# A change to a kernel

A Trainium2 kernel in raw Bass. Each change is traced through the code before it is run; then its result is given, and at the end why.

## The inputs

From the reference program:

~~~python
D_MODEL = 1024
BATCH = 1
SEQ = 256
DEPTH = 2
GRID_W = 64
N_MEM = 256
HEAD_DIM = 64
NORM_EPS = 1e-6
MEM_HEADS = 4
MEM_DIM = MEM_HEADS * HEAD_DIM
MIX_DIM = D_MODEL - MEM_DIM
NA_HEADS = MIX_DIM // HEAD_DIM
NA_WIN_H = 8
NA_WIN_W = 16
NA_QBLK_W = 16
NA_KBLK_W = NA_QBLK_W + NA_WIN_W
NA_IN = 3 * MIX_DIM + MEM_DIM
GLA_HEADS = 4
GLA_DK = MIX_DIM // 2 // GLA_HEADS
GLA_DV = MIX_DIM // GLA_HEADS
GLA_GATE_RANK = 16
GLA_TAU = 16.0
GLA_CHUNK = 64
GLA_IN = 2 * GLA_HEADS * GLA_DK + 2 * MIX_DIM + 2 * GLA_GATE_RANK + MEM_DIM
N_GROUPS = 4
EXPERTS_PER_GROUP = 8
N_EXPERTS = N_GROUPS * EXPERTS_PER_GROUP
TOP_K = 2
EXPERT_FF = 512
MOE_BLOCK = 256
N_NA_LAYERS = (DEPTH + 1) // 2
N_GLA_LAYERS = DEPTH // 2
kernel_name = "hybrid_na_gla_hmoe_encoder"
_drawn_inputs = setup_inputs
def setup_inputs(seed: int = 0) -> dict:
    key = jax.random.key(seed)
    ks = jax.random.split(key, 21)
    nrm = lambda k, shape, s: jax.random.normal(k, shape, jnp.float32) * s
    D = D_MODEL
    return {
        "x": nrm(ks[0], (BATCH, SEQ, D), 1.0),
        "mem": nrm(ks[1], (BATCH, N_MEM, D), 1.0),
        "mem_norm": 1.0 + nrm(ks[2], (D,), 0.02),
        "final_norm": 1.0 + nrm(ks[3], (D,), 0.02),
        "norm_mix": 1.0 + nrm(ks[4], (DEPTH, D), 0.02),
        "norm_ffn": 1.0 + nrm(ks[5], (DEPTH, D), 0.02),
        "w_mem_kv": nrm(ks[6], (DEPTH, D, 2 * MEM_DIM), D ** -0.5),
        "w_out": nrm(ks[7], (DEPTH, D, D), D ** -0.5),
        "na_w_in": nrm(ks[8], (N_NA_LAYERS, D, NA_IN), D ** -0.5),
        "na_rpb": nrm(ks[9], (N_NA_LAYERS, NA_HEADS, 2 * NA_WIN_H - 1, 2 * NA_WIN_W - 1), 0.1),
        "gla_w_in": nrm(ks[10], (N_GLA_LAYERS, D, GLA_IN), D ** -0.5),
        "gla_gate_up": nrm(ks[11], (N_GLA_LAYERS, 2, GLA_GATE_RANK, GLA_HEADS * GLA_DK), GLA_GATE_RANK ** -0.5),
        "gla_gate_bias": nrm(ks[12], (N_GLA_LAYERS, 2, GLA_HEADS * GLA_DK), 0.1),
        "gla_out_norm": 1.0 + nrm(ks[13], (N_GLA_LAYERS, GLA_DV), 0.02),
        "moe_w_group": nrm(ks[14], (DEPTH, D, N_GROUPS), D ** -0.5),
        "moe_b_group": nrm(ks[15], (DEPTH, N_GROUPS), 0.01),
        "moe_w_router": nrm(ks[16], (DEPTH, D, N_EXPERTS), D ** -0.5),
        "moe_b_router": nrm(ks[17], (DEPTH, N_EXPERTS), 0.01),
        "moe_w1": nrm(ks[18], (DEPTH, N_EXPERTS, D, EXPERT_FF), D ** -0.5),
        "moe_w3": nrm(ks[19], (DEPTH, N_EXPERTS, D, EXPERT_FF), D ** -0.5),
        "moe_w2": nrm(ks[20], (DEPTH, N_EXPERTS, EXPERT_FF, D), EXPERT_FF ** -0.5),
    }
def setup_inputs(seed=0):
    import zlib
    import numpy as np
    out = dict(_drawn_inputs(seed))
    spreads = {}
    factors = {'mem_norm': 8.0,
     'final_norm': 27.043,
     'moe_b_group': 29.672,
     'na_rpb': 4.206,
     'gla_gate_up': 4.6,
     'gla_gate_bias': 8.0,
     'gla_out_norm': 31.44,
     'moe_b_router': 8.0,
     'norm_ffn': 2.672}
    for name, (base, spread) in spreads.items():
        noise = np.random.default_rng([zlib.crc32(name.encode()), seed]).standard_normal(out[name].shape)
        drawn = base * np.exp(spread * noise) if base else spread * noise
        out[name] = __import__('jax').numpy.asarray(drawn.astype(out[name].dtype))
    for name, factor in factors.items():
        out[name] = (out[name] * factor).astype(out[name].dtype)
    return out
~~~

## The kernel

This version passes the check below. Parts that the changes do not touch are left out, as marked.

~~~python
from contextlib import ExitStack
import concourse.bass as bass
from concourse import mybir
F32 = mybir.dt.float32
I32 = mybir.dt.int32
ALU = mybir.AluOpType
ACT = mybir.ActivationFunctionType
AX_X = mybir.AxisListType.X
P = 128
D = 1024
T = 256
TT = T // P
KC = D // P
EPS = 1e-6
GRID = 64
DH = 64
MIX = 768
NPAIR = 6
MPAIR = 2
# ... lines 20 to 23 left out
NG, EG = 4, 8
NE = NG * EG
FF = 512
E4 = 4
CAP = 32
NQ = NE // E4
SELS = 2 * NQ + 2
FILLS = 12
SLOT = 4096
SLOTS = 10
XSLOTS = 8
PAIRS = NQ // 2
KV_AT = 3
ORDER = ((1, 2, 3, 4, 5, 7, 8, 0, 6, 9), (3, 9, 0, 1, 2, 7, 8, 4, 6, 5))
SLICED = [(0,)] + [()] * (NQ - 2) + [(2,)]
# ... lines 39 to 66 left out
def build(nc, x, mem, mem_norm, final_norm, norm_mix, norm_ffn, w_mem_kv, w_out, na_w_in, na_rpb, gla_w_in,
          gla_gate_up, gla_gate_bias, gla_out_norm, moe_w_group, moe_b_group, moe_w_router, moe_b_router,
          moe_w1, moe_w3, moe_w2, consts, out):
    with ExitStack() as ctx:
        def sb(name, shape, dt=F32):
            return ctx.enter_context(nc.sbuf_tensor(name, shape, dt))
        def sem(name):
            return ctx.enter_context(nc.semaphore(name))
# ... lines 75 to 79 left out
        gnorm = sb("gnorm", [P, DV])
        gup = sb("gup", [32, 2, HG * DK])
        gbias = sb("gbias", [DK, 2, HG])
        xres = sb("xres", [P, TT, D])
        xs = sb("xs", [P, TT, D])
        kTm1 = sb("kTm1", [P, MPAIR, T])
        vm1 = sb("vm1", [P, TT, MPAIR * P])
        st = sb("st", [P, 96])
        scrap = sb("scrap", [P, 2])
# ... lines 89 to 94 stand in the diff
            n = 1
            for v in dims:
                n *= v
            assert off + n <= base.shape[1]
            v = base[0:parts, off:off + n]
            if len(dims) == 1:
                return v
            names = "abcde"[:len(dims)]
            return v.rearrange(f"p ({' '.join(names)}) -> p {' '.join(names)}",
                               **{names[i]: dims[i] for i in range(1, len(dims))})
        ps = ctx.enter_context(nc.psum_tensor("ps", [P, 8, 512], F32))
# ... lines 106 to 142 left out
        ppos = cut(work, 0, TT, NE + E4)
# ... lines 144 to 146 left out
        selwT = cut(work, 672, TT, P)
# ... lines 148 to 151 left out
        yb = cut(work, 3488, D)
        lg = cut(work, 4512, TT, NG + NE)
        t4a = cut(work, 4600, TT, NG)
        goh = cut(work, 4608, TT, NG)
        gpen = cut(work, 4616, TT, NG)
        me = cut(work, 4624, TT, NE)
        oh1 = cut(work, 4688, TT, NE)
        oh2 = cut(work, 4752, TT, NE)
        t32a = cut(work, 4816, TT, NE)
        t32b = cut(work, 4880, TT, NE)
        msk = cut(work, 4944, TT, NE)
# ... lines 163 to 168 stand in the diff
        sqj = cut(ring, 5 * SLOT, 2 * D)
        def norm_src(i):
            return mem_tokens if i == 0 else xres
        s_x, s_mem, s_cst, s_rpb, s_small = sem("x_in"), sem("mem_in"), sem("const_in"), sem("rpb_in"), sem("small_in")
        s_gain = sem("gains_in")
# ... lines 174 to 179 stand in the diff
        ring_used = sem("ring_used")
        dchain = sem("dve_chain")
        sp_spare = sem("sp_spare")
# ... lines 183 to 189 stand in the diff
        n_hT = sem("normed")
        kv_mm = [sem(f"memkv_mm{i}") for i in range(2)]
        kv_cp = [sem(f"memkv_cp{i}") for i in range(2)]
# ... lines 193 to 222 left out
        rt_d = [sem(f"exp_in{i}") for i in range(2)]
        rt_e = [sem(f"exp_out{i}") for i in range(2)]
# ... lines 225 to 231 stand in the diff
                self.selT_mm = sem(f"selT_mm_{tag}")
                self.gathered = sem(f"gathered_{tag}")
                self.xsel_ready = sem(f"xsel_ready_{tag}")
                self.selwT_ready = sem(f"selwT_ready_{tag}")
                self.sig_done = sem(f"sigmoid_{tag}")
                self.silu = sem(f"silu_{tag}")
# ... lines 238 to 243 stand in the diff
        PRE0 = 10
        B1 = PRE0 + NQ * FILLS + 1
        PRE1 = B1 + 10
        def rows(w, c0, c1):
            return w.rearrange("(p k) n -> p k n", k=KC)[:, :, c0:c1]
# ... lines 249 to 254 left out
        kv_slot = ORDER[0][KV_AT * FILLS % SLOTS]
        kvw = [region(0, 0, 512, KC), region(kv_slot, 0, 512, KC)]
# ... lines 257 to 267 left out
        count = [0] * SLOTS
# ... lines 269 to 274 left out
        def expert_fills(l, n_fills, pre):
            slots, there = [], []
# ... lines 277 to 295 left out
        first, more = Quads("first"), Quads("more")
        class Main:
# ... lines 298 to 302 left out
            def used(self, pair, n):
                return self.pre + n
        class Extra:
# ... lines 306 to 310 left out
            def used(self, pair, n):
                return pair * (2 * FILLS) + (XSLOTS + n)
        more_in, more_used = [sem(f"more_in{i}") for i in range(XSLOTS)], sem("more_used")
        main = [Main(fills0, there0, PRE0), Main(fills1, there1, PRE1)]
        extra = Extra()
        def first_fill(l, g):
            return g * FILLS + (l == 0 and g >= KV_AT)
# ... lines 318 to 320 left out
        def rounds(eng, l):
            hi = eng.value_load(nround[0:1, l:l + 1], min_val=0, max_val=(l + 1) * (T // CAP - 1))
            return (eng.value_load(nround[0:1, 0:1], min_val=0, max_val=T // CAP - 1) if l else 0), hi
# ... lines 324 to 338 left out
        def _(sp):
            sp.dma_start(mem_tokens, mem[0].rearrange("(a p) d -> p a d", p=P)).then_inc(s_mem, 16)
            sp.dma_start(xres[:], x[0].rearrange("(a p) d -> p a d", p=P)).then_inc(s_x, 16)
            def free(l, n):
                if n < SLOTS:
                    sp.wait_ge(*(free0, free1)[l][main[l].slots[n]])
                else:
                    sp.wait_ge(ring_used, main[l].used(0, n - SLOTS + 1))
            def load(rn, slot, l, g, f, sliced):
                w, i = f // 4, f % 4
                whole = (w1v, w3v, w2v)[w][l]
                if w in sliced:
                    dst = slot_view(slot).rearrange("p (e n) -> p e n", e=E4)
                    src = whole[:, bass.ds(g * E4, E4), i * 1024:i * 1024 + 1024]
                else:
# ... lines 354 to 372 stand in the diff
                                for f in range(FILLS):
                                    n = s * FILLS + f
# ... lines 375 to 382 stand in the diff
            sp.dma_start(vmqw0, rows(win0, 2 * MIX, 3 * MIX + 256)).then_inc(ring_in[1], 16)
            for q in range(NPAIR // 2):
                for t in range(2):
                    c0 = t * MIX + q * 2 * P
                    sp.dma_start(qkw2[q][t], rows(win0, c0, c0 + 2 * P)).then_inc(ring_in[3 + q], 16)
                if q == 0:
                    for r in range(2):
                        for i in range(NA_DR):
                            src = bass.AP(tensor=na_rpb.tensor,
                                          offset=na_rpb.offset + (i + 5 - r) * RPB_W + 15 - (GRID - 1),
                                          ap=[[1, GRID], [RPB_H * RPB_W, 2 * NPAIR], [1, GRID]])
                            sp.dma_start(rpbt[64 * r:64 * r + 64, :, i, :], src).then_inc(s_rpb, 16)
            sp.dma_start(wow[0][1], wo_src[0][1]).then_inc(ring_in[6], 16)
            sp.wait_ge(s_gup0, 1)
            for dst, src in small_loads():
                sp.dma_start(dst, src).then_inc(s_small, 16)
            with nc.allow_non_contiguous_dma(reason="768 gate biases, feature on the partition"):
                for d in range(2):
                    sp.dma_start(gbias[:, d, :], gla_gate_bias[0, d].rearrange("(h p) -> p h", p=DK)).then_inc(s_small, 16)
            sp.wait_ge(ring_used, 1)
            sp.dma_start(wow[0][0], wo_src[0][0]).then_inc(ring_in[0], 16)
# ... lines 404 to 407 left out
            sp.wait_ge(ring_used, last_use(6))
            sp.dma_start(rw1, rows(win1, 3 * MIX, 3 * MIX + 288)).then_inc(ring_in[6], 16)
            sp.wait_ge(ring_used, max(last_use(3), last_use(9)))
            for t in range(2):
                for j in range(3):
                    slot = 3 if 3 * t + j < 4 else 9
                    for c0, w0, n in ((0, j * DK, DK), (DK, 3 * DK + 32 * j, 32)):
                        sp.dma_start(qkw1[t][j][:, :, c0:c0 + n],
                                     rows(win1, t * HG * DK + w0, t * HG * DK + w0 + n)).then_inc(ring_in[slot], 16)
            sp.wait_ge(ring_used, max(last_use(0), last_use(1), last_use(2)))
            sp.dma_start(vgw1, rows(win1, MIX, 3 * MIX)).then_inc(ring_in[0], 16)
            sp.wait_ge(ring_used, last_use(4))
            sp.dma_start(wow[1][1], wo_src[1][1]).then_inc(ring_in[4], 16)
# ... lines 421 to 426 stand in the diff
            nc.gpsimd.memset(gup[:], 0.0).then_inc(s_gup0, 1)
            pool.wait_ge(s_cst, 16)
            pool.wait_ge(s_rpb, 16 * 2 * NA_DR)
# ... lines 430 to 436 stand in the diff
            nc.gpsimd.memset(kc[:, 0, :, 0:1], 0.0).then_inc(resets, 1)
            nc.gpsimd.memset(kc[:, 1, :, CH - 1:CH], 0.0).then_inc(resets, 1)
        @block.tensor
        def _(pe):
            def arrived(a):
                pe.wait_ge(*a)
            def keep_warm(n, bank):
                for _ in range(n):
                    pe.matmul(ps[:, bank, :], ident, cst[:, 0:512], start=True, stop=True)
# ... lines 446 to 449 left out
            def transposes(i, src):
                for a in range(TT):
                    pe.wait_ge(n_xs, TT * XS_NTH[i] + a + 1)
                    transpose_tile(i, src, a, NBANK[i][a])
            def mem_kv(l):
                w = kvw[l]
                if l == 0:
                    arrived(landed_kv0)
                else:
                    slot, there = main[0].fill(0, KV_AT * FILLS)
                    pe.wait_ge(ring_in[slot], there)
                for m in range(MPAIR):
                    for k in range(KC):
                        t = pe.matmul(ps[:, KVB[l], m * T:(m + 1) * T], w[:, k, m * P:(m + 1) * P], memT[:, k, :],
                                      start=k == 0, stop=k == KC - 1)
                t.then_inc(kv_mm[l], 1)
                if l == 0:
                    pe.wait_ge(s_memv, 16)
                for a in range(TT):
                    for k in range(KC):
                        t = pe.matmul(ps[:, KVB[l] + 1, a * 256:a * 256 + 256], memT[:, k, a * P:(a + 1) * P], w[:, k, 256:512],
                                      start=k == 0, stop=k == KC - 1)
                t.then_inc(ring_used, 1)
# ... lines 473 to 513 left out
            def route(l):
                rb = RTB[l]
                keep_warm(1, rb + 1)
                logits(l, 1).then_inc(rt_mm[l], 1)
                keep_warm(7, rb + 1)
                pe.wait_ge(rt_m[l], 1)
                pe.matmul(ps[:, rb + 1, 0:NE], tri, msk[:, 0, :], start=True, stop=True)
                pe.matmul(ps[:, rb + 1, NE:2 * NE], ones, msk[:, 0, :], start=True, stop=False)
# ... lines 522 to 528 stand in the diff
                        t = pe.matmul(ps[:, k // 4, (k % 4) * P:(k % 4) * P + P], xs[:, a, k::KC],
                                      sel[:, a].rearrange("p e s -> p (e s)"), start=a == 0, stop=a == TT - 1)
                t.then_inc(rn.sig.gathered, 1)
                pe.wait_ge(rn.sig.sel_ready, sel_count + 1)
                for a in range(TT):
                    t = pe.transpose(ps[:, 2, a * P:(a + 1) * P], selw[:, a].rearrange("p e s -> p (e s)"), ident)
                t.then_inc(rn.sig.selT_mm, 1)
                def landed(f):
                    slot, there = rn.fill(pair, n0 + f)
                    pe.wait_ge(rn.ring_in[slot], there)
# ... lines 539 to 545 left out
                for m in range(2):
                    if m in sliced:
                        for f in range(4):
                            if m == 0 and f % 2 == 0:
                                pe.wait_ge(rn.sig.xsel_ready, c * 2 + f // 2 + 1)
# ... lines 551 to 555 left out
                            t.then_inc(rn.ring_used, 1)
                        continue
                    ws = [landed(4 * m + e) for e in range(E4)]
                    for k in range(KC):
                        if m == 0 and k % 4 == 0:
                            pe.wait_ge(rn.sig.xsel_ready, c * 2 + k // 4 + 1)
                        for e in range(E4):
                            t = up(m, k, e, ws[e][:, k * FF:k * FF + FF])
                            if k == KC - 1:
                                t.then_inc(rn.ring_used, 1)
                pe.wait_ge(rn.sig.act_ready, c + 1)
                for j in range(4):
                    t = pe.transpose(ps[:, 3, j * P:(j + 1) * P], act[:, j::4], ident)
                t.then_inc(rn.sig.actT_mm, 1)
# ... lines 570 to 608 stand in the diff
                    with pe.Fori(lo, hi) as r:
                        with pe.Fori(0, PAIRS) as pair:
# ... lines 611 to 616 stand in the diff
                return lambda h, kt: vm[l][:, kt, m * P + 64 * h:m * P + 64 * h + 64]
            pe.wait_ge(s_cst, 16)
            keep_warm(2, 7)
            transposes(0, mem_tokens)
            transposes(1, xs)
            pe.wait_ge(n_hT, TT)
            mem_kv(0)
# ... lines 624 to 631 left out
            pe.wait_ge(kv_cp[0], 2)
            scores(0, 0, mqT0[:, 0, :], kTm[0][:, 0, :])
            for m in range(MPAIR):
# ... lines 635 to 638 left out
                t.then_inc((v_mm[0], ring_used)[m], m + 1)
# ... lines 640 to 644 left out
            for p in range(NPAIR):
# ... lines 646 to 654 left out
                t.then_inc(qk_mm if p % 2 == 0 else ring_used, 1)
# ... lines 656 to 675 left out
            out_proj(0, 0, (5,), 5).then_inc(ring_used, 2)
            out_proj(0, 1, (7, 0, 1, 2), 5)
            pe.wait_ge(res[0], 1)
            transpose_tile(2, xres, 0, NBANK[2][0])
            out_proj(0, 1, (3, 4), 5)
            logits(0, 0)
            out_proj(0, 1, (5,), 5).then_inc(ring_used, 2)
            keep_warm(1, RTB[0] + 1)
            pe.wait_ge(res[0], 2)
# ... lines 685 to 691 stand in the diff
            for k in range(KC):
                t = pe.matmul(ps[0:32, 4, 0:T], rw1[:, k, 0:32], hT1[:, k, :], start=k == 0, stop=k == KC - 1)
# ... lines 694 to 698 left out
            t.then_inc(ring_used, 1)
# ... lines 700 to 715 left out
            t.then_inc(ring_used, 2)
# ... lines 717 to 818 left out
            out_proj(1, 1, (5,), 5).then_inc(ring_used, 2)
# ... lines 820 to 825 left out
        def _(act_e):
# ... lines 827 to 829 left out
            def table(func):
                nc.scalar.activation(scrap[:, 1:2], scrap[:, 0:1], func).then_inc(s_scrap, 1)
            def norm(i):
                src = norm_src(i)
# ... lines 834 to 843 stand in the diff
                act_e.wait_ge(ring_used, (1, main[0].used(0, KV_AT * FILLS + 1))[l])
                nc.scalar.copy(vm[l].rearrange("p a n -> p (a n)"), ps[:, KVB[l] + 1, :]).then_inc(kv_cp[l], 1)
            def exps(l, n, prob, raw):
                act_e.wait_ge(at_mx, n + 1)
                for h in range(2):
                    for a in range(TT):
                        i = 2 * h + a
                        src = ps[:, 2 + h, a * T:(a + 1) * T] if raw else prob[:, h, a, :]
                        nc.scalar.activation(prob[:, h, a, :], src, ACT.Exp, bias=st[:, 40 + i:41 + i],
                                             scale=DH ** -0.5 if raw else 1.0,
                                             accum_out=st[:, 44 + i:45 + i]).then_inc(at_ex, 1)
# ... lines 855 to 871 left out
            def quad(rn, c, pair, n0):
                act_e.wait_ge(rn.sig.selT_mm, c + 1)
                nc.scalar.copy(selwT.rearrange("p a t -> p (a t)"), ps[:, 2, 0:T]).then_inc(rn.sig.selwT_ready, 1)
                act_e.wait_ge(rn.ring_used, rn.used(pair, n0 + 4))
# ... lines 876 to 889 stand in the diff
                    with act_e.Fori(lo, hi) as r:
# ... lines 891 to 898 stand in the diff
            norm(1)
            copy_kv(0)
            act_e.wait_ge(mq_mm, 1)
            nc.scalar.copy(mqT0.rearrange("p m t -> p (m t)"), ps[:, 2, :]).then_inc(mq_cp[0], 1)
            for m in range(MPAIR):
# ... lines 904 to 906 left out
                else:
                    act_e.wait_ge(ring_used, 3)
# ... lines 909 to 912 left out
            for p in range(NPAIR):
# ... lines 914 to 916 left out
                else:
                    act_e.wait_ge(ring_used, 3 + (p + 1) // 2)
# ... lines 919 to 926 left out
            table(ACT.Sqrt)
            norm(2)
# ... lines 929 to 935 stand in the diff
            act_e.wait_ge(ring_used, B1 + 1)
# ... lines 937 to 940 left out
            nc.scalar.activation(ki, ki, ACT.Ln, bias=1.0).then_inc(l_ln, 1)
            def copy_qk(j):
                if j < 2:
                    act_e.wait_ge(gq_mm, j + 1)
                else:
                    act_e.wait_ge(ring_used, B1 + 3)
                for dst, src in ((slice(0, DK), slice(0, DK)), (slice(32 * j, 32 * j + 32), slice(DK, P))):
                    h = j if dst.start == 0 and dst.stop == DK else HG - 1
                    nc.scalar.mul(qT[dst, h, :], ps[src, 4 + j, 0:T], DK ** -0.5).then_inc(gq_cp, 1)
                    nc.scalar.copy(kT[dst, h, :], ps[src, 4 + j, T:2 * T]).then_inc(gq_cp, 1)
# ... lines 951 to 953 left out
            nc.scalar.activation(qs, bcum, ACT.Exp, scale=1 / 16).then_inc(e_done, 1)
            act_e.wait_ge(d_mid, 2)
            nc.scalar.activation(ki, qi, ACT.Exp, scale=-1 / 16).then_inc(e_done, 1)
            act_e.wait_ge(e_done, 2)
            nc.scalar.activation(qi, qi, ACT.Exp, scale=1 / 16).then_inc(e_done, 1)
            act_e.wait_ge(d_last, 2)
            nc.scalar.activation(ks, ks, ACT.Exp, scale=1 / 16).then_inc(e_done, 1)
# ... lines 961 to 987 left out
            for a in range(TT):
                if a == 0:
                    act_e.wait_ge(o_mm, 1)
                else:
                    act_e.wait_ge(ring_used, B1 + 8)
                for h in range(HG):
                    i = HG * a + h
                    nc.scalar.activation(sqj[:, i * DV:(i + 1) * DV], ps[:, OB[a] + h // 2, (h % 2) * DV:(h % 2 + 1) * DV],
                                         ACT.Square, accum_out=st[:, 64 + i:65 + i]).then_inc(o_sq, 1)
                act_e.wait_ge(o_var, a + 1)
                nc.scalar.activation(st[:, 80 + HG * a:84 + HG * a], st[:, 72 + HG * a:76 + HG * a], ACT.Sqrt).then_inc(o_sd, 1)
# ... lines 999 to 1003 left out
            norm(4)
            route(1)
# ... lines 1006 to 1021 stand in the diff
            V = nc.vector
            cnt = [0]
            def link(ins):
                cnt[0] += 1
# ... lines 1026 to 1036 stand in the diff
                V.tensor_tensor(hdst[:, :, a * P:(a + 1) * P],
# ... lines 1038 to 1046 stand in the diff
                    link(V.tensor_reduce(st[:, 36:40].rearrange("p (h a) -> p h a", h=2),
                                         ps[:, 2:4, :].rearrange("p h (a k) -> p h a k", a=TT), AX_X, ALU.max))
                    V.tensor_scalar(st[:, 40:44], st[:, 36:40], -DH ** -0.5, None, ALU.mult).then_inc(at_mx, 1)
                    return
                for h in range(2):
                    for a in range(TT):
                        bias = rpbt[:, 2 * (n - MPAIR) + h, 2 - 2 * a:6 - 2 * a, :].rearrange("p r c -> p (r c)")
                        link(V.scalar_tensor_tensor(prob[:, h, a, :], ps[:, 2 + h, a * T:(a + 1) * T], DH ** -0.5, bias,
                                                    ALU.mult, ALU.add))
                link(V.tensor_reduce(st[:, 36:40].rearrange("p (h a) -> p h a", h=2), prob, AX_X, ALU.max))
                V.tensor_scalar(st[:, 40:44], st[:, 36:40], -1.0, None, ALU.mult).then_inc(at_mx, 1)
            def softmax_div(l, n, prob):
                dve.wait_ge(at_ex, 4 * (n + 1))
                link(V.reciprocal(st[:, 60:64], st[:, 44:48]))
                V.tensor_tensor(prob.rearrange("p h a k -> p (h a) k"), prob.rearrange("p h a k -> p (h a) k"),
                                st[:, 60:64].unsqueeze(2).to_broadcast([P, 4, T]), ALU.mult).then_inc(at_p, 1)
            def add_mixed(l):
                i = 2 * l + 2
                for a in range(TT):
                    if a == 0 and l == 0:
                        dve.wait_ge(ring_used, PRE0 - 2)
                    elif a == 0:
                        dve.wait_ge(wo_mm, 1)
                    else:
                        dve.wait_ge(ring_used, (PRE0, PRE1)[l])
                    V.tensor_tensor(xres[:, a, :], xres[:, a, :],
                                    ps[:, WOB[l][a]:WOB[l][a] + 2, :].rearrange("p b n -> p (b n)"),
                                    ALU.add).then_inc(res[l], 1)
# ... lines 1075 to 1078 left out
            def one_hot(dst, vals, top, n, tmp):
                im = iotam[:, 0:n].unsqueeze(1).to_broadcast([P, TT, n])
                for a in range(TT):
                    ins = V.scalar_tensor_tensor(tmp[:, a, :], vals[:, a, :], top[:, a:a + 1], iotam[:, 0:n],
# ... lines 1083 to 1087 left out
            def route(l):
# ... lines 1089 to 1107 left out
                V.tensor_tensor(msk, oh1, oh2, ALU.add).then_inc(rt_m[l], 1)
# ... lines 1109 to 1115 left out
            def gates(l):
# ... lines 1117 to 1123 left out
                link(V.tensor_tensor(t32a, oh1, sc[:, 9, :].unsqueeze(2).to_broadcast([P, TT, NE]), ALU.mult))
                link(V.tensor_tensor(t32b, oh2, sc[:, 10, :].unsqueeze(2).to_broadcast([P, TT, NE]), ALU.mult))
                link(V.tensor_tensor(wtok[:, :, 0:NE], t32a, t32b, ALU.add))
            def further_rounds(l):
                link(V.tensor_tensor(cmp8, ntmp[:, 0:1].to_broadcast([P, 8]), cst[:, C_THR:C_THR + 8], ALU.is_gt))
                link(V.tensor_reduce(ntmp[:, 1:2], cmp8, AX_X, ALU.add))
                if l == 0:
                    link(V.tensor_copy(roundf[:], ntmp[:, 1:2]))
# ... lines 1132 to 1188 stand in the diff
            dve.wait_ge(s_x, 16)
            scale_tokens(1, xs)
# ... lines 1191 to 1199 left out
                softmax_max(0, n, prob0, False)
                softmax_div(0, n, prob0)
# ... lines 1202 to 1208 stand in the diff
            dve.wait_ge(z_mm, 1)
            for d in range(2):
                V.tensor_tensor(qs[:, d].rearrange("p (h t) -> p h t", t=T),
                                ps[0:DK, 2 * d:2 * d + 2, :].rearrange("p b (h t) -> p (b h) t", t=T),
                                gbias[:, d, :].unsqueeze(2).to_broadcast([DK, HG, T]), ALU.add).then_inc(z_sb, 1)
            dve.wait_ge(z_sb, 2)
            V.scalar_tensor_tensor(ki, qs, -1.0, qs, ALU.mult, ALU.min).then_inc(l_na, 1)
# ... lines 1216 to 1218 left out
            V.tensor_tensor_scan(bcum[:, 0], ks[:, 0], qi[:, 0], 0.0, ALU.mult, ALU.add).then_inc(d_b, 1)
            V.tensor_tensor_scan(bcum[:, 1][:, ::-1], ks[:, 1][:, ::-1], qi[:, 1][:, ::-1], 0.0, ALU.mult, ALU.add).then_inc(d_b, 1)
# ... lines 1221 to 1233 left out
            for i, (e, by, s) in enumerate(((qs, qT, None), (ki, kT, k_in), (qi, qT, q_in), (ks, kT, k_st))):
# ... lines 1235 to 1239 left out
                for d in range(2):
                    V.tensor_tensor(e[:, d], e[:, d], by.rearrange("p h t -> p (h t)"), ALU.mult).then_inc(s, 1)
# ... lines 1242 to 1252 left out
            def new_state(i):
# ... lines 1254 to 1261 left out
                for h in range(HG):
                    ins = V.scalar_tensor_tensor(state[:, d, step, h, :], state[:, d, step - 1, h, :],
# ... lines 1264 to 1278 left out
            for a in range(TT):
                dve.wait_ge(o_sq, HG * (a + 1))
                V.tensor_scalar(st[:, 72 + HG * a:76 + HG * a], st[:, 64 + HG * a:68 + HG * a], 1.0 / DV, EPS,
                                ALU.mult, ALU.add).then_inc(o_var, 1)
                dve.wait_ge(o_sd, a + 1)
                link(V.reciprocal(st[:, 88 + HG * a:92 + HG * a], st[:, 80 + HG * a:84 + HG * a]))
                o = ps[:, OB[a]:OB[a] + 2, 0:2 * DV].rearrange("p b (h v) -> p b h v", h=2)
                r = st[:, 88 + HG * a:88 + HG * a + HG].rearrange("p (b h) -> p b h", h=2)
                link(V.tensor_tensor(sig1[:, a].rearrange("p (b h v) -> p b h v", b=2, h=2), o,
                                     r.unsqueeze(3).to_broadcast([P, 2, 2, DV]), ALU.mult))
                V.tensor_tensor(g1[:, a, :], g1[:, a, :], sig1[:, a, :], ALU.mult).then_inc(o_mix, 1)
# ... lines 1290 to 1304 stand in the diff
    from concourse.bass_utils import run_bass_kernel_spmd as run
    nc = bacc.Bacc("TRN2", target_bir_lowering=False, num_devices=1, dynamic_dma_scratch_size=1024)
# ... lines 1307 to 1320 left out
~~~

## The check

Each version is built for the chip and then run in the instruction-level simulator with its race detector on. The run must end, and the outputs must be finite and agree with the reference within bounds. A version can fail by a data race, a semaphore race, a deadlock, NaN or inf, wrong values, a read of memory that it has not written, or a refusal by the build. The simulator fills memory that was never written with NaN and refuses most reads of bytes that still belong to an earlier tile. The race detector takes semaphore waits and drains, with what follows from them, as order. Queue order serves between TensorE's matmuls and transposes, except in the row-tile case below; on another engine it does not order a compute instruction's write after an earlier compute instruction's read, whatever the distance. It also counts as data races, when nothing orders them, two engines on one PSUM bank and 32-partition quadrant, reads included; two matmuls from different row tiles of one tiling mode into one bank and quadrant; and two Pool instructions in which different Q7 cores both read or both write the same 16 partitions, the cores being counted from each operand's start partition. A wait on an engine's compute instruction covers its earlier compute instructions. Most reads of SBUF or PSUM bytes last written under another tensor's name are refused, padding included.

## Change 1, to the kernel above

~~~diff
--- before.py
+++ after.py
@@ -89,6 +89,7 @@
         st_dec = sb("st_dec", [DK, 2, HG * NCH])
         nround = sb("nround", [P, 2], I32)
         roundf = sb("roundf", [P, 1])
+        eps = sb("eps", [P, 1])
         work = sb("work", [P, 5120])
         tail = sb("tail", [P, 2048])
         def cut(base, off, *dims, parts=P):
@@ -163,6 +164,7 @@
         sc = cut(work, 5008, 16, TT)
         cmp8 = cut(work, 5040, 8)
         ntmp = cut(work, 5048, 2)
+        pposx = cut(work, 4600, TT, NE + E4)
         mem_tokens = cut(ring, 9 * SLOT + 2048, TT, D)
         fin = cut(ring, 5 * SLOT, TT, D)
         fnorm = cut(tail, 0, D)
@@ -174,6 +176,7 @@
         s_memv = sem("memory_v_weights_in")
         s_gup0 = sem("gup_zeroed")
         s_scrap = sem("scrap_written")
+        s_eps = sem("eps_written")
         s_fn = sem("final_norm_in")
         s_out = sem("out_written")
         ring_in = [sem(f"ring_in{i}") for i in range(SLOTS)]
@@ -183,7 +186,6 @@
         fin_ready = sem("final_ready")
         next_round = sem("next_round")
         n_sq = sem("squares")
-        n_var = sem("variance")
         n_sd = sem("deviation")
         n_xs = sem("scaled")
         n_tr = sem("transposed")
@@ -225,7 +227,8 @@
         rt_m = [sem(f"routed{i}") for i in range(2)]
         rt_p = [sem(f"positions{i}") for i in range(2)]
         rt_n = [sem(f"rounds{i}") for i in range(2)]
-        moe_done = [sem(f"moe_done{i}") for i in range(2)]
+        again = [sem(f"last_group_selected_again{i}") for i in range(2)]
+        extra_done = [sem(f"further_rounds_done{i}") for i in range(2)]
         class Quads:
             def __init__(self, tag):
                 self.sel_ready = sem(f"sel_ready_{tag}")
@@ -238,6 +241,7 @@
                 self.act_ready = sem(f"act_ready_{tag}")
                 self.actT_mm = sem(f"actT_mm_{tag}")
                 self.actT_ready = sem(f"actT_ready_{tag}")
+                self.down_half = sem(f"down_first_half_{tag}")
                 self.yb_ready = sem(f"yb_ready_{tag}")
                 self.scattered = sem(f"scattered_{tag}")
                 self.added = sem(f"added_{tag}")
@@ -354,19 +358,11 @@
                     dst = slot_view(slot).unsqueeze(1)
                     src = whole[:, bass.ds(g * E4 + i, 1), :]
                 sp.dma_start(dst, src).then_inc(rn.ring_in[slot], 16)
-            def experts(l):
-                for g in range(NQ):
-                    n0 = first_fill(l, g)
-                    if l == 0 and g == KV_AT:
-                        free(0, n0 - 1)
-                        sp.dma_start(kvw[1], rows(w_mem_kv[1], 0, 512)).then_inc(ring_in[kv_slot], 16)
-                    for f in range(FILLS):
-                        free(l, n0 + f)
-                        load(main[l], main[l].slots[n0 + f], l, g, f, SLICED[g])
+            def further(l, n0):
                 sp.wait_ge(rt_n[l], 1)
                 lo, hi = rounds(sp, l)
                 with sp.If(hi > lo):
-                    sp.wait_ge(ring_used, (B1, PRE1 + NQ * FILLS)[l])
+                    sp.wait_ge(ring_used, main[l].used(0, n0))
                     with sp.Fori(lo, hi) as r:
                         with sp.Fori(0, PAIRS) as pair:
                             for s in range(2):
@@ -375,8 +371,19 @@
                                     slot, _ = extra.fill(0, n)
                                     sp.wait_ge(more_used, extra.used(r * PAIRS + pair, n - XSLOTS + 1))
                                     load(extra, slot, l, pair * 2 + s, f, ())
-                    sp.wait_ge(moe_done[l], 1)
+                    sp.wait_ge(extra_done[l], 1)
                     sp.sem_inc(sp_spare, 1)
+            def experts(l):
+                for g in range(NQ):
+                    n0 = first_fill(l, g)
+                    if g == NQ - 1:
+                        further(l, n0)
+                    if l == 0 and g == KV_AT:
+                        free(0, n0 - 1)
+                        sp.dma_start(kvw[1], rows(w_mem_kv[1], 0, 512)).then_inc(ring_in[kv_slot], 16)
+                    for f in range(FILLS):
+                        free(l, n0 + f)
+                        load(main[l], main[l].slots[n0 + f], l, g, f, SLICED[g])
             sp.sem_inc(more_used, XSLOTS)
             sp.dma_start(kvw[0][:, :, 0:256], rows(w_mem_kv[0], 0, 256)).then_inc(ring_in[0], 16)
             sp.dma_start(kvw[0][:, :, 256:512], rows(w_mem_kv[0], 256, 512)).then_inc(s_memv, 16)
@@ -421,6 +428,8 @@
             sp.wait_ge(ring_used, B1 + 1)
             sp.dma_start(wow[1][0], wo_src[1][0]).then_inc(ring_in[6], 16)
             experts(1)
+            sp.wait_ge(fin_ready, 1)
+            sp.dma_start(out[0, 0:P, :], fin[:, 0, :]).then_inc(s_out, 16)
             sp.wait_ge(s_out, 32)
         @block.gpsimd
         def _(pool):
@@ -430,7 +439,8 @@
             rows_of = rpbt.rearrange("p h i c -> p (h i) c")
             nc.gpsimd.tensor_tensor(rows_of, rows_of, cst[:, C_NAM:C_NAM + GRID].unsqueeze(1).to_broadcast(
                 [P, 2 * NPAIR * NA_DR, GRID]), ALU.add).then_inc(s_mask, 1)
-            pool.wait_ge(moe_done[0], 1)
+            pool.wait_ge(kv_mm[1], 1)
+            pool.wait_ge(first.added, NQ * 4)
             kc = ks.rearrange("p d (n c) -> p d n c", c=CH)
             nc.gpsimd.memset(ks, 1.0).then_inc(resets, 1)
             pool.wait_ge(resets, 1)
@@ -522,7 +532,7 @@
                 pe.matmul(ps[:, rb + 1, NE:2 * NE], tri, msk[:, 1, :], start=False, stop=True).then_inc(rt_p[l], 1)
                 pe.matmul(ps[:, rb + 2, 0:NE], ones, msk[:, 0, :], start=True, stop=False)
                 pe.matmul(ps[:, rb + 2, 0:NE], ones, msk[:, 1, :], start=False, stop=True).then_inc(rt_p[l], 1)
-            def quad(rn, c, pair, n0, sel_count, warm=0, sliced=()):
+            def quad(rn, c, pair, n0, sel_count, sliced=()):
                 pe.wait_ge(rn.sig.sel_ready, sel_count)
                 for k in range(KC):
                     for a in range(TT):
@@ -570,39 +580,32 @@
                 pe.wait_ge(rn.sig.actT_ready, c + 1)
                 if 2 in sliced:
                     for j in range(4):
-                        keep_warm(warm, 2)
                         w = landed(8 + j)
                         for half in range(2):
                             for e in range(E4):
                                 o = e * D + half * 512
                                 t = down(j, half, e, w[:, o:o + 512])
+                            if (j, half) == (3, 0):
+                                t.then_inc(rn.sig.down_half, 1)
                         t.then_inc(rn.ring_used, 1)
                 else:
                     ws = [landed(8 + e) for e in range(E4)]
-                    for j in range(4):
-                        for half in range(2):
+                    for half in range(2):
+                        for j in range(4):
                             for e in range(E4):
                                 o = j * D + half * 512
                                 t = down(j, half, e, ws[e][:, o:o + 512])
                                 if (j, half) == (3, 1):
                                     t.then_inc(rn.ring_used, 1)
-                keep_warm(warm // 2, 2)
+                        if half == 0:
+                            t.then_inc(rn.sig.down_half, 1)
                 pe.wait_ge(rn.sig.selwT_ready, c + 1)
-                pe.wait_ge(rn.sig.yb_ready, c * 2 + 2)
-                for a in range(TT):
-                    for half in range(2):
-                        t = pe.matmul(ps[:, 4 + 2 * a + half, :], selwT[:, a, :], yb[:, half * 512:half * 512 + 512],
-                                      start=True, stop=True)
-                    t.then_inc(rn.sig.scattered, 1)
-            def experts(l):
-                for g in range(NQ):
-                    if l == 0 and g == KV_AT:
-                        mem_kv(1)
-                        pe.wait_ge(kv_cp[1], 2)
-                    quad(main[l], l * NQ + g, 0, first_fill(l, g), l * SELS + 2 * g + 1,
-                         2 if g == NQ - 1 else 0, SLICED[g])
-                if l == 0:
-                    keep_warm(6, 2)
+                for half in range(2):
+                    pe.wait_ge(rn.sig.yb_ready, c * 2 + half + 1)
+                    for a in range(TT):
+                        pe.matmul(ps[:, 4 + 2 * a + half, :], selwT[:, a, :], yb[:, half * 512:half * 512 + 512],
+                                  start=True, stop=True).then_inc(rn.sig.scattered, 1)
+            def further(l):
                 pe.wait_ge(rt_n[l], 1)
                 lo, hi = rounds(pe, l)
                 with pe.If(hi > lo):
@@ -611,6 +614,15 @@
                             for s in range(2):
                                 quad(extra, r * NQ + pair * 2 + s, r * PAIRS + pair, s * FILLS,
                                      r * SELS + pair * 4 + (2 * s + 1))
+                    pe.wait_ge(again[l], 2)
+            def experts(l):
+                for g in range(NQ):
+                    if l == 0 and g == KV_AT:
+                        mem_kv(1)
+                        pe.wait_ge(kv_cp[1], 2)
+                    if g == NQ - 1:
+                        further(l)
+                    quad(main[l], l * NQ + g, 0, first_fill(l, g), l * SELS + 2 * g + 1, SLICED[g])
             def v_na(p):
                 return lambda h, kt: v0[:, kt, p * P + 64 * h:p * P + 64 * h + 64]
             def v_mem(l, m):
@@ -685,7 +697,6 @@
             transpose_tile(2, xres, 1, NBANK[2][1])
             route(0)
             experts(0)
-            pe.wait_ge(moe_done[0], 1)
             transposes(3, xs)
             pe.wait_ge(n_hT, TT * 4)
             arrived(landed_r)
@@ -834,10 +845,13 @@
                 for a in range(TT):
                     if i in (2, 4):
                         act_e.wait_ge(res[i // 2 - 1], a + 1)
+                    if i in (3, 5):
+                        act_e.wait_ge(first.added, ((i - 3) // 2 * NQ + NQ - 1) * 4 + 3 + a)
                     nc.scalar.activation(xs[:, a, :], src[:, a, :], ACT.Square,
                                          accum_out=st[:, 2 * i + a:2 * i + a + 1]).then_inc(n_sq, 1)
-                act_e.wait_ge(n_var, i + 1)
-                nc.scalar.activation(st[:, 24 + 2 * i:26 + 2 * i], st[:, 12 + 2 * i:14 + 2 * i], ACT.Sqrt).then_inc(n_sd, 1)
+                    act_e.wait_ge(n_sq, TT * i + a + 1)
+                    nc.scalar.activation(st[:, 24 + 2 * i + a:25 + 2 * i + a], st[:, 2 * i + a:2 * i + a + 1], ACT.Sqrt,
+                                         bias=eps[:, 0:1], scale=1.0 / D).then_inc(n_sd, 1)
             def copy_kv(l):
                 act_e.wait_ge(kv_mm[l], 1)
                 nc.scalar.copy(kTm[l].rearrange("p m t -> p (m t)"), ps[:, KVB[l], :]).then_inc(kv_cp[l], 1)
@@ -876,14 +890,13 @@
                 nc.scalar.activation(sg, ps[:, 4, :], ACT.Sigmoid).then_inc(rn.sig.sig_done, 1)
                 act_e.wait_ge(rn.sig.actT_mm, c + 1)
                 nc.scalar.copy(actT.rearrange("p j s -> p (j s)"), ps[:, 3, :]).then_inc(rn.sig.actT_ready, 1)
-                act_e.wait_ge(rn.ring_used, rn.used(pair, n0 + 12))
                 for half in range(2):
+                    if half == 0:
+                        act_e.wait_ge(rn.sig.down_half, c + 1)
+                    else:
+                        act_e.wait_ge(rn.ring_used, rn.used(pair, n0 + 12))
                     nc.scalar.copy(yb[:, half * 512:half * 512 + 512], ps[:, 6 + half, :]).then_inc(rn.sig.yb_ready, 1)
-            def experts(l):
-                for g in range(NQ):
-                    if l == 0 and g == KV_AT:
-                        copy_kv(1)
-                    quad(main[l], l * NQ + g, 0, first_fill(l, g))
+            def further(l):
                 act_e.wait_ge(rt_n[l], 1)
                 lo, hi = rounds(act_e, l)
                 with act_e.If(hi > lo):
@@ -891,8 +904,17 @@
                         with act_e.Fori(0, PAIRS) as pair:
                             for s in range(2):
                                 quad(extra, r * NQ + pair * 2 + s, r * PAIRS + pair, s * FILLS)
+                    act_e.wait_ge(extra_done[l], 1)
+            def experts(l):
+                for g in range(NQ):
+                    if l == 0 and g == KV_AT:
+                        copy_kv(1)
+                    if g == NQ - 1:
+                        further(l)
+                    quad(main[l], l * NQ + g, 0, first_fill(l, g))
             act_e.wait_ge(s_scrap, 1)
             table(ACT.Sqrt)
+            act_e.wait_ge(s_eps, 1)
             act_e.wait_ge(s_mem, 16)
             norm(0)
             act_e.wait_ge(s_x, 16)
@@ -929,7 +951,6 @@
             route(0)
             experts(0)
             table(ACT.Sqrt)
-            act_e.wait_ge(moe_done[0], 1)
             norm(3)
             act_e.wait_ge(r_mm, 1)
             nc.scalar.copy(rT, ps[0:32, 4, 0:T]).then_inc(r_cp, 1)
@@ -1006,16 +1027,9 @@
             act_e.dma_start(fnorm, final_norm.rearrange("(o d) -> o d", o=1).to_broadcast([P, D])).then_inc(s_fn, 16)
             experts(1)
             table(ACT.Sqrt)
-            act_e.wait_ge(moe_done[1], 1)
-            for a in range(TT):
-                nc.scalar.activation(xs[:, a, :], xres[:, a, :], ACT.Square,
-                                     accum_out=st[:, 10 + a:11 + a]).then_inc(n_sq, 1)
-            for a in range(TT):
-                act_e.wait_ge(n_var, 6 + a)
-                nc.scalar.activation(st[:, 34 + a:35 + a], st[:, 22 + a:23 + a], ACT.Sqrt).then_inc(n_sd, 1)
-            for a in range(TT):
-                act_e.wait_ge(fin_ready, a + 1)
-                act_e.dma_start(out[0, a * P:(a + 1) * P, :], fin[:, a, :]).then_inc(s_out, 16)
+            norm(5)
+            act_e.wait_ge(fin_ready, 2)
+            act_e.dma_start(out[0, P:T, :], fin[:, 1, :]).then_inc(s_out, 16)
             act_e.wait_ge(s_out, 32)
         @block.vector
         def _(dve):
@@ -1026,11 +1040,14 @@
                 ins.then_inc(dchain, 1)
                 dve.wait_ge(dchain, cnt[0])
             def norm_scale(i):
-                dve.wait_ge(n_sq, TT * (i + 1))
-                V.tensor_scalar(st[:, 12 + 2 * i:14 + 2 * i], st[:, 2 * i:2 * i + 2], 1.0 / D, EPS, ALU.mult, ALU.add).then_inc(n_var, 1)
-                dve.wait_ge(n_sd, i + 1)
+                dve.wait_ge(n_sd, TT * (i + 1))
                 link(V.reciprocal(st[:, 48 + 2 * i:50 + 2 * i], st[:, 24 + 2 * i:26 + 2 * i]))
                 return st[:, 48 + 2 * i:50 + 2 * i]
+            def tile_scale(i, a):
+                dve.wait_ge(n_sd, TT * i + a + 1)
+                r = st[:, 48 + 2 * i + a:49 + 2 * i + a]
+                link(V.reciprocal(r, st[:, 24 + 2 * i + a:25 + 2 * i + a]))
+                return r
             def columns(i, a, hdst):
                 dve.wait_ge(n_tr, TT * i + a + 1)
                 b = NBANK[i][a]
@@ -1038,9 +1055,8 @@
                                 ps[:, b:b + 2, :].rearrange("p b (k t) -> p (b k) t", t=P),
                                 gcol[:, i, :].unsqueeze(2).to_broadcast([P, KC, P]), ALU.mult).then_inc(n_hT, 1)
             def scale_tokens(i, dst):
-                r = norm_scale(i)
                 for a in range(TT):
-                    V.tensor_scalar(dst[:, a, :], norm_src(i)[:, a, :], r[:, a:a + 1], None, ALU.mult).then_inc(n_xs, 1)
+                    V.tensor_scalar(dst[:, a, :], norm_src(i)[:, a, :], tile_scale(i, a), None, ALU.mult).then_inc(n_xs, 1)
             def softmax_max(l, n, prob, raw):
                 dve.wait_ge(at_sc, n + 1)
                 if raw:
@@ -1132,57 +1148,65 @@
                     V.tensor_copy(nround[:, 0:1], ntmp[:, 1:2]).then_inc(rt_n[l], 1)
                 else:
                     V.tensor_tensor(nround[:, 1:2], roundf[:], ntmp[:, 1:2], ALU.add).then_inc(rt_n[l], 1)
-            def select(rn, g):
+            def select(pos, done, g):
                 V.tensor_tensor(sel, iota.unsqueeze(1).unsqueeze(1).to_broadcast([P, TT, E4, CAP]),
-                                ppos[:, :, bass.ds(g * E4, E4)].unsqueeze(3).to_broadcast([P, TT, E4, CAP]),
-                                ALU.is_equal).then_inc(rn.sig.sel_ready, 1)
-            def select_w(rn, g, count):
-                dve.wait_ge(rn.sig.sel_ready, count)
+                                pos[:, :, bass.ds(g * E4, E4)].unsqueeze(3).to_broadcast([P, TT, E4, CAP]),
+                                ALU.is_equal).then_inc(done, 1)
+            def select_w(done, g, count):
+                dve.wait_ge(done, count)
                 V.tensor_tensor(selw, sel, wtok[:, :, bass.ds(g * E4, E4)].unsqueeze(3).to_broadcast([P, TT, E4, CAP]),
-                                ALU.mult).then_inc(rn.sig.sel_ready, 1)
-            def quad(rn, l, c, pair, n0, g, sel_count):
+                                ALU.mult).then_inc(done, 1)
+            def quad(rn, l, c, pair, n0, g, sel_count, pos):
                 dve.wait_ge(rn.sig.gathered, c + 1)
                 for b in range(2):
                     V.tensor_tensor(xsel[:, 4 * b:4 * b + 4, :], ps[:, b, :].rearrange("p (k t) -> p k t", t=P),
                                     gcol[:, 2 + 2 * l, 4 * b:4 * b + 4].unsqueeze(2).to_broadcast([P, 4, P]),
                                     ALU.mult).then_inc(rn.sig.xsel_ready, 1)
                 dve.wait_ge(rn.sig.sel_ready, sel_count)
-                select(rn, g + 1)
+                select(pos, rn.sig.sel_ready, g + 1)
                 dve.wait_ge(rn.sig.selT_mm, c + 1)
-                select_w(rn, g + 1, sel_count + 1)
+                select_w(rn.sig.sel_ready, g + 1, sel_count + 1)
                 dve.wait_ge(rn.sig.sig_done, c + 1)
                 V.tensor_tensor(sg, sg, ps[:, 4, :], ALU.mult).then_inc(rn.sig.silu, 1)
                 dve.wait_ge(rn.sig.silu, c + 1)
                 dve.wait_ge(rn.ring_used, rn.used(pair, n0 + 8))
                 V.tensor_tensor(act, sg, ps[:, 5, :], ALU.mult).then_inc(rn.sig.act_ready, 1)
-                for a in range(TT):
-                    dve.wait_ge(rn.sig.scattered, c * 2 + a + 1)
-                    V.tensor_tensor(xres[:, a, :], xres[:, a, :], ps[:, 4 + 2 * a:6 + 2 * a, :].rearrange("p b n -> p (b n)"),
-                                    ALU.add).then_inc(rn.sig.added, 1)
-                dve.wait_ge(rn.sig.added, c * 2 + 2)
+                for half in range(2):
+                    for a in range(TT):
+                        cols = xres[:, a, half * 512:half * 512 + 512]
+                        dve.wait_ge(rn.sig.scattered, c * 4 + (2 * half + a + 1))
+                        V.tensor_tensor(cols, cols, ps[:, 4 + 2 * a + half, :], ALU.add).then_inc(rn.sig.added, 1)
+                dve.wait_ge(rn.sig.added, c * 4 + 4)
+            def further(l):
+                dve.wait_ge(rt_n[l], 1)
+                lo, hi = rounds(dve, l)
+                with dve.If(hi > lo):
+                    link(V.tensor_copy(pposx, ppos))
+                    with dve.Fori(lo, hi) as r:
+                        V.tensor_scalar(pposx, pposx, -float(CAP), None, ALU.add).then_inc(next_round, 1)
+                        dve.wait_ge(next_round, r + 1)
+                        select(pposx, more.sel_ready, 0)
+                        select_w(more.sel_ready, 0, r * SELS + 1)
+                        with dve.Fori(0, PAIRS) as pair:
+                            for s in range(2):
+                                quad(extra, l, r * NQ + pair * 2 + s, r * PAIRS + pair, s * FILLS, pair * 2 + s,
+                                     r * SELS + pair * 4 + (2 + 2 * s), pposx)
+                    select(ppos, again[l], NQ - 1)
+                    select_w(again[l], NQ - 1, 1)
+                    V.memset(scrap[:, 0:1], 1.0).then_inc(extra_done[l], 1)
             def experts(l):
-                select(main[l], 0)
+                select(ppos, first.sel_ready, 0)
                 dve.wait_ge(rt_p[l], 2)
                 link(V.tensor_reduce(ntmp[:, 0:1], ps[:, RTB[l] + 2, 0:NE], AX_X, ALU.max))
                 gates(l)
-                select_w(main[l], 0, l * SELS + 1)
+                select_w(first.sel_ready, 0, l * SELS + 1)
                 further_rounds(l)
                 for g in range(NQ):
-                    quad(main[l], l, l * NQ + g, 0, first_fill(l, g), g, l * SELS + 2 + 2 * g)
-                dve.wait_ge(rt_n[l], 1)
-                lo, hi = rounds(dve, l)
-                with dve.If(hi > lo):
-                    with dve.Fori(lo, hi) as r:
-                        V.tensor_scalar(ppos, ppos, -float(CAP), None, ALU.add).then_inc(next_round, 1)
-                        dve.wait_ge(next_round, r + 1)
-                        select(extra, 0)
-                        select_w(extra, 0, r * SELS + 1)
-                        with dve.Fori(0, PAIRS) as pair:
-                            for s in range(2):
-                                quad(extra, l, r * NQ + pair * 2 + s, r * PAIRS + pair, s * FILLS, pair * 2 + s,
-                                     r * SELS + pair * 4 + (2 + 2 * s))
-                V.tensor_copy(ntmp[:, 0:1], xres[:, 0, 0:1]).then_inc(moe_done[l], 1)
+                    if g == NQ - 1:
+                        further(l)
+                    quad(main[l], l, l * NQ + g, 0, first_fill(l, g), g, l * SELS + 2 + 2 * g, ppos)
             V.memset(scrap[:], 1.0).then_inc(s_scrap, 1)
+            V.memset(eps[:], EPS).then_inc(s_eps, 1)
             dve.wait_ge(s_mem, 16)
             dve.wait_ge(s_cst, 16)
             scale_tokens(0, mem_tokens)
@@ -1202,7 +1226,6 @@
             add_mixed(0)
             route(0)
             experts(0)
-            dve.wait_ge(moe_done[0], 1)
             scale_tokens(3, xs)
             for a in range(TT):
                 columns(3, a, hT1)
@@ -1290,15 +1313,9 @@
             add_mixed(1)
             route(1)
             experts(1)
-            dve.wait_ge(moe_done[1], 1)
             dve.wait_ge(s_fn, 16)
             for a in range(TT):
-                dve.wait_ge(n_sq, TT * 5 + a + 1)
-                V.tensor_scalar(st[:, 22 + a:23 + a], st[:, 10 + a:11 + a], 1.0 / D, EPS, ALU.mult, ALU.add).then_inc(n_var, 1)
-            for a in range(TT):
-                dve.wait_ge(n_sd, 6 + a)
-                link(V.reciprocal(st[:, 58 + a:59 + a], st[:, 34 + a:35 + a]))
-                V.scalar_tensor_tensor(fin[:, a, :], xres[:, a, :], st[:, 58 + a:59 + a], fnorm, ALU.mult, ALU.mult).then_inc(fin_ready, 1)
+                V.scalar_tensor_tensor(fin[:, a, :], xres[:, a, :], tile_scale(5, a), fnorm, ALU.mult, ALU.mult).then_inc(fin_ready, 1)
 def kernel(**inputs):
     import numpy as np
     import concourse.bacc as bacc
~~~

### Trace

**Step 1. Hunks in order.**
- `eps` [P,1] is added. `pposx` is cut at `work` 4600. `s_eps` is added and `n_var` goes.
- `moe_done` becomes `again` and `extra_done`; `down_half` is added.
- SP: `further` runs before the last group's loads. Output tile 0 goes out from SP.
- Pool: its wait becomes `kv_mm[1]` and `first.added` 32.
- PE: warm-ups go, the non-sliced down loop becomes half-major, and the scatter is split by half with four increments. `further` comes before group 7 with `again[l]` at 2.
- ACT: `norm` takes Square and Sqrt per tile with bias `eps`. `yb` half 0 waits for `down_half`. `further` is moved.
- DVE: `tile_scale` is added and `select` takes a position tensor and a semaphore. The adds are per half. `further` copies `ppos` through `link`, runs the rounds, and selects group 7 again.
- The `moe_done` waits of every engine go.

**Step 2. Norm counts.** For norm i, tile a, ACT increments `n_sq` to 2i+a+1, waits for it, and then `n_sd` reaches the same number. For i=0: 1, 2. For i=3: 7, 8. For i=5: 11, 12. DVE's `tile_scale` waits for `TT * i + a + 1`, and `norm_scale` for 2(i+1). Columns 0..11, 24..35 and 48..59 of `st` are disjoint and stay below 60:64. Sqrt gets value/D + EPS, as before. `eps` is written by `V.memset(eps[:], EPS)`, and `act_e.wait_ge(s_eps, 1)` stands before the first norm. Python evaluates `tile_scale(i, a)` before the outer instruction is issued. The counts agree.

**Step 3. Does norm(3) read half-added tokens?** In one quad the adds are (half 0, a0), (half 0, a1), (half 1, a0), (half 1, a1), so group 7 gives 29, 30, 31, 32. ACT waits for 28+3+a, that is 31 and 32. Layer 1 gives 60+3+a, 63 and 64. Each tile is complete when read. The Square also writes `xs`, which PE's gather read; that gather precedes the scatters that DVE waited for. PE's `transposes(3, xs)` waits for `n_xs`, which DVE raises after its last add. The dropped waits are replaced.

**Step 4. PSUM in the split scatter.** Half 0 of down ends in bank 6 and ACT copies bank 6 while PE fills bank 7. Scatter half 0 writes banks 4 and 6 after `yb_ready` 2c+1, so ACT's read of 6 is over. Half 1 writes 5 and 7 after 2c+2. DVE reads bank 4 while PE writes 5: different banks. The next quad's up into bank 4 waits for `xsel_ready`, which DVE raises after `added` 4c+4. In the sliced order, (3,0) is the last matmul into bank 6 and increments `down_half` there. No conflict shows in the printed lines; the body of `down` is left out.

**Step 5. sel and selw across the moved rounds.** Quad 6 on DVE already selects group 7, with first-count 16 at the end of that quad. If rounds run, `sel` is overwritten from `pposx`: `more.sel_ready` rises by 2+16=18 per round, equal to SELS. Then `select(ppos, again[l], NQ - 1)` makes `again` 1, `select_w` waits for 1 and makes it 2, and PE waits for 2. Group 8 reads columns 32:36 of 36, in bounds. These waits all sit inside the If, and so do their increments.

**Step 6. pposx bytes.** It covers 4600 to 4672, over `t4a`, `goh`, `gpen` and part of `me`. Those are routing temporaries. Group 0's linked operations and six completed quads lie between, and `added` covers DVE's earlier accesses. The copy writes all 72 columns before the subtraction. Closed as far as the lines are printed.

**Step 7. SP and the ring.** Layer 0: n0 = 7·12+1 = 85, `used` = 95; layer 1: 84 above PRE1. PE reaches those counts by finishing quad 6, with no need for group 7's fills. SP then waits for `extra_done` before group 7's loads. The extra slots do not meet the main fills. `extra_done` comes from a memset of `scrap[:, 0:1]`. ACT's earlier table reads precede its `yb` copies, which DVE reached through scatter, and ACT's later table waits for `extra_done`. Ordered.

**Step 8. The link inside a runtime If.** `link` is Python:
`cnt[0] += 1`, `ins.then_inc(dchain, 1)`, `dve.wait_ge(dchain, cnt[0])`.
The count grows when the code is traced. The new line is
`with dve.If(hi > lo):` followed by `link(V.tensor_copy(pposx, ppos))`.
Is the increment made when the branch is not taken? The copy is skipped, `dchain` stays at some N, while Python's `cnt` is N+1. The old If held no `link`; it used `next_round` with register values. No printed line inside an Else raises `dchain` to match.

Next on DVE in layer 0: quad 7 has no `link`. Then `scale_tokens(3, xs)` calls `tile_scale(3, 0)`, whose `link(V.reciprocal(...))` is numbered N+2 and raises `dchain` to N+1. DVE waits for N+2 for ever. `n_xs` stays behind and PE stops in `transposes(3, xs)`; SP, ACT and Pool follow in turn.

**Step 9. Is the branch taken?** Layer 0: `hi` counts thresholds that the largest expert load exceeds, and CAP is 32. There are 256 tokens with two choices each over 32 experts, a mean of 16. `norm_ffn` at 2.672 makes router logits of spread about 2.7; group biases are about 0.3 and expert biases 0.08, so the load is only mildly skewed. A spread near 5 puts 32 about three deviations up; an overflow is possible but unlikely. Layer 1 has the same structure: if its branch is skipped, `tile_scale(5, 0)` is the next `link` and hangs. A pass needs overflow in both layers.

**Step 10. Remaining places.** Pool's wait for `first.added` 32 follows all layer 0 work, since the extra rounds precede group 7. The output takes two DMAs of 16, and both waits are for 32; `fin_ready` 1 and 2 guard the tiles. The new SBUF tensor grows each partition by a few bytes; the total cannot be formed.

**Step 11. Weighing.** The data and PSUM orders close. The conditional `link` leaves `dchain` one short whenever a layer has no further round, which the input distribution makes likely in layer 0. The forecast is a hang on DVE at the first linked instruction after `experts(0)`. What would save the version is overflow past 32 tokens in both layers.

Verdict before the run: it deadlocks (chance of passing: 13 in 100).

### Result

The version deadlocked.

~~~text
DeadlockException: Deadlock detected!
simulate(): machine quiescent with 58 timeline(s) still parked — deadlock:
  core 0 I-2934: parked on SemWait { wait: SyncWait { sync_type: semaphore, id: 129, ant_name: Some("scaled"), wait_mode: sem_ge_imm, wait_value: Some(5), wait_reg: None }, receive_overhead_ns: 29 }
  core 0 I-495: parked on SemWait { 
~~~

## Trying a fix

Step 8 found it. The first parked line, `scaled` at 5, is PE in `transposes(3, xs)`; the second is cut. The slip is `link` under `dve.If`, its only use in a runtime branch; counting the copy unconditionally repairs both layers and needs no semaphore.

~~~diff
--- before.py
+++ after.py
@@ -1181,6 +1181,6 @@
                 dve.wait_ge(rt_n[l], 1)
                 lo, hi = rounds(dve, l)
+                link(V.tensor_copy(pposx, ppos))
                 with dve.If(hi > lo):
-                    link(V.tensor_copy(pposx, ppos))
                     with dve.Fori(lo, hi) as r:
                         V.tensor_scalar(pposx, pposx, -float(CAP), None, ALU.add).then_inc(next_round, 1)
~~~

The copy now always raises `dchain`, so the count and Python's `cnt` agree on both paths. It writes 72 columns over routing temporaries whose work is over, and its wait precedes group 7's adds. No space or semaphore is added. The main risk is a race or value fault beyond `transposes(3, xs)` that the deadlock hid, likely in left-out lines; the printed orders otherwise close. Chance of passing: 82 in 100.

The patched version passed the check.

The pass confirms the forecast of an end to the deadlock; the patched version was not run on a chip. The patch cures the fault and keeps the rest of the change. It gives up skipping the copy of `pposx` where a layer has no further round. Since layer 0 takes none, its rounds and `again[0]` stay unexercised; layer 1's branch is not shown either way. No other printed `link` stands in a runtime branch. The values of `XS_NTH` are left out and DVE's own parked wait is not in the printed part of the message; the two printed calls of `scale_tokens` before `scale_tokens(3, xs)` raise `scaled` to 4, which fits PE parked at 5.

## Why change 1 failed

The rule comes from the code: a constant wait whose value is counted while the code is traced needs every path to raise the semaphore by as much as the counter rose. Before the change the branch held no `link`; its first wait used `next_round` with the loop's own value, inside the branch, so an untaken branch left no debt. The debugging page of the Trainium skill names unsatisfiable semaphore waits as a cause of hangs, so a chip taking the same path would likely hang too.

The trace in hindsight. The forecast of a deadlock was right. Step 8 decided it.

One part of step 8 is false of Pool's own section: "SP, ACT and Pool follow in turn". Pool's last outside waits are `kv_mm[1]` at 1 and `first.added` at 32. Both are met before the hang, and its remaining lines wait only on its own `resets`, so Pool finishes its own section.

Step 9 estimated the expert load by a guess. The deadlock settles that layer 0 took no further round, since a taken branch would have kept `dchain` in step. That run never reached layer 1's branch. Steps 4 and 6 rested partly on left-out lines. Step 6 also miscounts: groups 0 to 6 make seven completed quads before the copy, not six, which leaves its conclusion standing.

To carry over. When an instruction stands under a runtime If and its wait value comes from a counter kept while tracing, check that the untaken path leaves that semaphore equal to the counter at the next wait outside.
